# A change to a kernel

A Trainium2 kernel in Tile. Each change is traced through the code before it is run; then its result is given, and at the end why.

## The inputs

From the reference program:

~~~python
D_MODEL = 1024
BATCH = 1
SEQ = 1024
DEPTH = 1
MIX_WIDTH = D_MODEL
GLA_WIDTH = MIX_WIDTH // 2
CONV_WIDTH = MIX_WIDTH - GLA_WIDTH
GLA_HEADS = 4
GLA_DV = GLA_WIDTH // GLA_HEADS
GLA_DK = GLA_DV // 2
GLA_KEY_WIDTH = GLA_HEADS * GLA_DK
GATE_RANK = 16
GATE_TAU = 16.0
CHUNK = 64
CONV_GROUPS = 8
CONV_K = 3
D_FF = 2816
EPS = 1e-6
SPLIT_SIZES = (GLA_KEY_WIDTH,
               GLA_KEY_WIDTH,
               GLA_WIDTH,
               GLA_WIDTH,
               GATE_RANK,
               CONV_WIDTH,
               CONV_WIDTH,
               CONV_WIDTH)
SPLIT_POINTS = tuple(int(v) for v in np.cumsum(SPLIT_SIZES)[:-1])
PROJ_WIDTH = int(sum(SPLIT_SIZES))
kernel_name = "hymba_style_gla_shortconv_macaron"
_drawn_inputs = setup_inputs
def setup_inputs(seed: int = 0) -> dict:
    key = jax.random.key(seed)
    ks = jax.random.split(key, 20)
    f32 = jnp.float32
    def nrm(k, shape, fan_in):
        return jax.random.normal(k, shape, f32) * (fan_in ** -0.5)
    def gain(k, shape):
        return 1.0 + 0.02 * jax.random.normal(k, shape, f32)
    return {
        "x": jax.random.normal(ks[0], (BATCH, SEQ, D_MODEL), f32),
        "ffn1_norm": gain(ks[1], (DEPTH, D_MODEL)),
        "ffn1_w_gate": nrm(ks[2], (DEPTH, D_MODEL, D_FF), D_MODEL),
        "ffn1_w_up": nrm(ks[3], (DEPTH, D_MODEL, D_FF), D_MODEL),
        "ffn1_w_down": nrm(ks[4], (DEPTH, D_FF, D_MODEL), D_FF),
        "mix_norm": gain(ks[5], (DEPTH, D_MODEL)),
        "w_in": nrm(ks[6], (DEPTH, D_MODEL, PROJ_WIDTH), D_MODEL),
        "w_a2": nrm(ks[7], (DEPTH, GATE_RANK, GLA_KEY_WIDTH), GATE_RANK),
        "b_a": 0.01 * jax.random.normal(ks[8], (DEPTH, GLA_KEY_WIDTH), f32),
        "gla_out_norm": gain(ks[9], (DEPTH, GLA_DV)),
        "conv_w": nrm(ks[10], (DEPTH, CONV_K, CONV_WIDTH), CONV_K),
        "w_out": nrm(ks[11], (DEPTH, MIX_WIDTH, D_MODEL), MIX_WIDTH),
        "ffn2_norm": gain(ks[12], (DEPTH, D_MODEL)),
        "ffn2_w_gate": nrm(ks[13], (DEPTH, D_MODEL, D_FF), D_MODEL),
        "ffn2_w_up": nrm(ks[14], (DEPTH, D_MODEL, D_FF), D_MODEL),
        "ffn2_w_down": nrm(ks[15], (DEPTH, D_FF, D_MODEL), D_FF),
        "final_norm": gain(ks[16], (D_MODEL,)),
    }
def setup_inputs(seed=0):
    import zlib
    import numpy as np
    out = dict(_drawn_inputs(seed))
    spreads = {}
    factors = {'ffn1_norm': 4.558,
     'b_a': 23.446,
     'gla_out_norm': 34.388,
     'ffn2_norm': 8.0,
     'final_norm': 8.177}
    for name, (base, spread) in spreads.items():
        noise = np.random.default_rng([zlib.crc32(name.encode()), seed]).standard_normal(out[name].shape)
        drawn = base * np.exp(spread * noise) if base else spread * noise
        out[name] = __import__('jax').numpy.asarray(drawn.astype(out[name].dtype))
    for name, factor in factors.items():
        out[name] = (out[name] * factor).astype(out[name].dtype)
    return out
~~~

## The kernel

This version passes the check below. Lines that stand in the diff are not repeated here, as marked.

~~~python
from contextlib import ExitStack
import numpy as np
import concourse.bass as bass
import concourse.tile as tile
from concourse import mybir
from concourse._compat import with_exitstack
F32 = mybir.dt.float32
F32R = mybir.dt.float32r
I32 = mybir.dt.int32
AF = mybir.ActivationFunctionType
ALU = mybir.AluOpType
P = 128
D = 1024
T = 1024
KT = D // P
NT = T // P
HALF = 512
DFF = 2816
NG = DFF // 256
H = 4
DK = 64
LEVELS = (64, 32, 16, 8, 4, 2, 1)
EPS = 1e-6
TAU = 16.0
GRP = {"q": 0, "k": 1, "g": 2, "u": 4, "b": 6, "c": 8}
@with_exitstack
def trunk(ctx: ExitStack, tc: tile.TileContext, a, out):
    nc = tc.nc
    ctx.enter_context(nc.allow_non_contiguous_dma(reason="small layouts"))
    cp = ctx.enter_context(tc.tile_pool(name="cp", bufs=1))
    xp = ctx.enter_context(tc.tile_pool(name="xp", bufs=1))
    hp = ctx.enter_context(tc.tile_pool(name="hp", bufs=4))
    rp = ctx.enter_context(tc.tile_pool(name="rp", bufs=3))
    wp = ctx.enter_context(tc.tile_pool(name="wp", bufs=8))
    gp = ctx.enter_context(tc.tile_pool(name="gp", bufs=8))
    mp = ctx.enter_context(tc.tile_pool(name="mp", bufs=6))
    sp = ctx.enter_context(tc.tile_pool(name="sp", bufs=2))
    pp = ctx.enter_context(tc.tile_pool(name="pp", bufs=8, space=bass.MemoryType.PSUM))
    uid = [0]
    def nm(s):
        uid[0] += 1
        return f"{s}_{uid[0]}"
    def bank(s):
        return pp.tile([P, 512], F32, tag="ps", name=nm(s))
    def gl(s, dt=F32):
        return gp.tile([P, 1024], dt, tag="g", name=nm(s))
    def md(s, dt=F32):
        return mp.tile([P, 1024], dt, tag="m", name=nm(s))
    xs = []
    for t in range(NT):
        xs.append(xp.tile([P, D], F32, tag=f"x{t}", name=f"x{t}"))
    def load_x(t):
        nc.sync.dma_start(out=xs[t], in_=a["x"][t * P:(t + 1) * P, :])
    def load_gain(name):
        g = md("gain")
        nc.gpsimd.dma_start(out=g, in_=a[name].partition_broadcast(P))
        return g
    ident = cp.tile([P, P], F32, name="ident")
    nc.scalar.dma_start(out=ident, in_=a["ident"])
    nhalf = cp.tile([P, 4], F32, name="nhalf")
    nc.vector.memset(nhalf, -0.5)
    def split(src, hi, lo):
        nc.scalar.copy(hi, src)
        nc.vector.tensor_tensor(lo, src, hi.bitcast(F32), op=ALU.subtract)
    def load_unit(src):
# ... lines 66 to 77 stand in the diff
        r = sp.tile([P, 4], F32, tag="rs", name=nm("rs"))
        nc.gpsimd.tensor_tensor(r[:, :n], ms[:, :n], nhalf[:, :n], op=ALU.pow)
        return r
    def normed(t, gain):
        xn = md("xn")
        ss = sp.tile([P, 4], F32, tag="ss", name=nm("ss"))
        nc.scalar.activation(xn, xs[t], AF.Square, accum_out=ss[:, 0:1])
# ... lines 85 to 94 stand in the diff
            ps = bank("tp")
            for k in range(4):
                kk = 4 * j + k
# ... lines 98 to 112 stand in the diff
        return ps
    def down(t, acts, wds, scale):
        for dh in range(2):
# ... lines 116 to 162 stand in the diff
        split(ra, wa[:, :, 0:16], wa[:, :, 16:32])
        ps = bank("alr")
        i = 0
        for k in range(KT):
# ... lines 167 to 311 stand in the diff
            for c in range(2):
                for p in range(2):
# ... lines 314 to 324 stand in the diff
            po = bank("o")
            for p in range(2):
                if not first:
                    o = p * 512 + c * P
                    nc.tensor.matmul(po[:, p * 256:(p + 1) * 256], qi[:, o:o + P], state[:, p, :],
# ... lines 330 to 337 stand in the diff
                for h in range(H):
                    p0, p = DK * (h % 2), h // 2
                    pv = pst[p0:p0 + DK, p * P:(p + 1) * P]
                    nc.tensor.matmul(pv, kt[:, c * 256 + h * DK:c * 256 + (h + 1) * DK],
                                     v[:, h * P:(h + 1) * P], start=True, stop=True)
                for h in range(H):
                    p0, p = DK * (h % 2), h // 2
                    pv = pst[p0:p0 + DK, p * P:(p + 1) * P]
# ... lines 346 to 413 stand in the diff
    nc.vector.memset(ones, 1.0)
    masks = cp.tile([P, len(LEVELS), 64], I32, name="masks")
    nc.scalar.dma_start(out=masks, in_=a["masks"])
    ind = cp.tile([P, 2], F32, name="ind")
    nc.scalar.dma_start(out=ind, in_=a["ind"])
    w_a2 = cp.tile([32, 256], F32, name="w_a2")
    for i in range(2):
        nc.scalar.dma_start(out=w_a2[16 * i:16 * i + 16, :], in_=a["w_a2"])
    b_a = cp.tile([P, 2], F32, name="b_a")
    nc.scalar.dma_start(out=b_a, in_=a["b_a"])
    gon = cp.tile([P, 1], F32, name="gon")
    nc.scalar.dma_start(out=gon, in_=a["gla_out_norm"])
# ... lines 426 to 465 stand in the diff
def _constants():
    j = np.arange(P)[:, None]
    masks = np.zeros((P, len(LEVELS), 64), np.int32)
    for li, s in enumerate(LEVELS):
        i = (np.arange(64) // s) * 2 * s
        masks[:, li, :] = (j >= i[None]) & (j < i[None] + s)
    ind = np.zeros((P, 2), np.float32)
    ind[:DK, 0] = 1
    ind[DK:, 1] = 1
    return {"ident": np.eye(P, dtype=np.float32), "masks": masks, "ind": ind}
def kernel(**inputs):
    import concourse.bacc as bacc
    from concourse.bass_utils import run_bass_kernel_spmd
    i = {k: np.asarray(v) for k, v in inputs.items()}
    w = i["w_in"][0]
    fm = np.concatenate([w[:, 0:512], w[:, 1024:1536], w[:, 1552:3088]], axis=1)
    arr = {
        "x": i["x"].reshape(T, D),
        "ffn1_norm": i["ffn1_norm"].reshape(D),
        "mix_norm": i["mix_norm"].reshape(D),
        "ffn2_norm": i["ffn2_norm"].reshape(D),
        "final_norm": i["final_norm"].reshape(D),
        "ffn1_w_gate": _cut(i["ffn1_w_gate"][0], 4, 256),
        "ffn1_w_up": _cut(i["ffn1_w_up"][0], 4, 256),
        "ffn1_w_down": i["ffn1_w_down"][0],
        "ffn2_w_gate": _cut(i["ffn2_w_gate"][0], 4, 256),
        "ffn2_w_up": _cut(i["ffn2_w_up"][0], 4, 256),
        "ffn2_w_down": i["ffn2_w_down"][0],
        "w_fm": _cut(fm, 4, 256),
        "w_v": _cut(w[:, 512:1024], 2, 512)[0],
        "w_a1": w[:, 1536:1552].reshape(KT, P, 16).transpose(1, 0, 2),
        "w_a2": i["w_a2"][0],
        "b_a": i["b_a"].reshape(2, P).T,
        "gla_out_norm": i["gla_out_norm"].reshape(P, 1),
        "conv_w": i["conv_w"][0].reshape(3, 4, P).transpose(2, 1, 0),
        "w_out": i["w_out"][0],
    }
    arr.update(_constants())
    arr = {k: np.ascontiguousarray(v) for k, v in arr.items()}
    nc = bacc.Bacc("TRN2", target_bir_lowering=False, num_devices=1)
    aps = {k: nc.dram_tensor(f"in_{k}", v.shape, mybir.dt.from_np(v.dtype), kind="ExternalInput").ap()
           for k, v in arr.items()}
    out = nc.dram_tensor("out_0", (T, D), F32, kind="ExternalOutput").ap()
    with tile.TileContext(nc) as tc:
        trunk(tc, aps, out)
    r = run_bass_kernel_spmd(nc, [{f"in_{k}": v for k, v in arr.items()}], core_ids=[0])
    return r.results[0]["out_0"].reshape(i["x"].shape)
~~~

## The check

Each version is built for the chip and then run in the instruction-level simulator with its race detector on. The run must end, and the outputs must be finite and agree with the reference within bounds. A version can fail by a data race, a semaphore race, a deadlock, NaN or inf, wrong values, a read of memory that it has not written, or a refusal by the build. The simulator fills memory that was never written with NaN and refuses most reads of bytes that still belong to an earlier tile. Tile gives a tile its slot at its first write; tiles of one tag take their slots in the order in which the code first writes them, while other ready work may be reordered; a deadlock over slots is found when the kernel is built.

## Change 1, to the kernel above

~~~diff
--- before.py
+++ after.py
@@ -66,12 +66,47 @@
         raw = rp.tile([P, 1024], F32, tag="raw", name=nm("raw"))
         nc.sync.dma_start(out=raw, in_=src)
         return raw
-    def weight(src, pool=None):
-        raw = load_unit(src)
-        mk = pool or (lambda s, dt: wp.tile([P, 1024], dt, tag="w", name=nm(s)))
-        hi, lo = mk("whi", F32R), mk("wlo", F32R)
-        split(raw, hi, lo)
-        return hi, lo
+    todo = list(order(a))
+    ready, used = [], {"w": 0, "g": 0}
+    cap = {"w": 4, "g": 2}
+    def ahead(n=1):
+        for _ in range(n):
+            if not todo or used[todo[0][0]] >= cap[todo[0][0]]:
+                return
+            tag, src = todo.pop(0)
+            used[tag] += 1
+            raw = load_unit(src)
+            mk = gl if tag == "g" else lambda s, dt: wp.tile([P, 1024], dt, tag="w", name=nm(s))
+            hi, lo = mk("whi", F32R), mk("wlo", F32R)
+            split(raw, hi, lo)
+            ready.append((tag, hi, lo))
+    def take(n):
+        while len(ready) < n:
+            k = len(ready)
+            ahead()
+            assert len(ready) > k
+        us = ready[:n]
+        del ready[:n]
+        return us
+    def retire(us):
+        for u in us:
+            used[u[0]] -= 1
+    clock, later = [0.0], []
+    def spawn(gen, wait=0.0):
+        later.append([clock[0] + wait, gen])
+    def tick(us):
+        ahead()
+        clock[0] += us
+        for e in list(later):
+            if e[0] <= clock[0]:
+                w = next(e[1], None)
+                if w is None:
+                    later.remove(e)
+                else:
+                    e[0] = clock[0] + w
+    def finish():
+        while later:
+            tick(100.0)
     def rstd_of(ss, n, width):
         ms = sp.tile([P, 4], F32, tag="ms", name=nm("ms"))
         nc.vector.tensor_scalar(ms[:, :n], ss[:, :n], 1.0 / width, EPS, op0=ALU.mult, op1=ALU.add)
@@ -85,10 +120,13 @@
         r = rstd_of(ss, 1, D)
         nc.vector.scalar_tensor_tensor(xn, xs[t], r[:, 0:1], gain, op0=ALU.mult, op1=ALU.mult)
         return xn
-    def norm_tile(t, gain, hs):
+    def new_h(hs):
+        hs.append(tuple(hp.tile([P, KT, HALF], F32R, tag="h", name=nm("h")) for _ in range(2)))
+    def norm_tile(t, gain, hs, wait=5.0):
         xn = normed(t, gain)
-        if t % 4 == 0:
-            hs.append(tuple(hp.tile([P, KT, HALF], F32R, tag="h", name=nm("h")) for _ in range(2)))
+        yield wait
+        if len(hs) == t // 4:
+            new_h(hs)
         hi, lo = hs[t // 4]
         c0 = (t % 4) * P
         for j in range(2):
@@ -98,15 +136,14 @@
                 nc.tensor.transpose(ps[:, k * P:(k + 1) * P], xn[:, kk * P:(kk + 1) * P], ident)
             v = ps.rearrange("p (k c) -> p k c", k=4)
             split(v, hi[:, 4 * j:4 * j + 4, c0:c0 + P], lo[:, 4 * j:4 * j + 4, c0:c0 + P])
-    def passes(st, mv):
-        return ((st[0], mv[0]), (st[0], mv[1]), (st[1], mv[0]))
+    PASSES = ((0, 0), (0, 1), (1, 0))
     def proj(units, f, h):
         ps = bank("pj")
         n = 0
         for kh in range(2):
-            w = [u.rearrange("p (k c) -> p k c", k=4) for u in units[kh]]
+            w = [u.rearrange("p (k c) -> p k c", k=4) for u in units[kh][1:]]
             for k in range(4):
-                for i, j in ((0, 0), (0, 1), (1, 0)):
+                for i, j in PASSES:
                     nc.tensor.matmul(ps, w[i][:, k, f * P:(f + 1) * P], h[j][:, 4 * kh + k, :],
                                      start=(n == 0), stop=(n == 23))
                     n += 1
@@ -116,47 +153,52 @@
             ps = bank("dn")
             n, last = 0, 3 * len(acts) - 1
             for (st, wd) in zip(acts, wds):
-                for i, j in ((0, 0), (0, 1), (1, 0)):
-                    nc.tensor.matmul(ps, st[i], wd[j][:, dh * 512:(dh + 1) * 512],
+                for i, j in PASSES:
+                    nc.tensor.matmul(ps, st[i], wd[1 + j][:, dh * 512:(dh + 1) * 512],
                                      start=(n == 0), stop=(n == last))
                     n += 1
             xv = xs[t][:, dh * 512:(dh + 1) * 512]
             nc.vector.scalar_tensor_tensor(xv, ps, scale, xv, op0=ALU.mult, op1=ALU.add)
-    def ffn(wg, wu, wd, hs, after):
-        for g in range(NG):
-            sg, act = {}, {}
-            def gate(n):
-                sg[n] = md("sg")
-                for f in range(2):
-                    ps = proj(ug, f, hs[n])
-                    nc.scalar.activation(sg[n][:, f * 512:(f + 1) * 512], ps, AF.Silu)
-            def up(n):
-                for f in range(2):
-                    ps = proj(uu, f, hs[n])
-                    sv = sg[n][:, f * 512:(f + 1) * 512]
-                    nc.vector.tensor_tensor(sv, ps, sv, op=ALU.mult)
-                act[n] = gl("ahi", F32R), gl("alo", F32R)
-                split(sg[n], *act[n])
-            ug = [weight(wg[g, kh]) for kh in range(2)]
-            if g > 0:
-                gate(0)
-                gate(1)
-            uu = [weight(wu[g, kh]) for kh in range(2)]
-            for n in range(2):
-                if g == 0:
-                    gate(n)
-                up(n)
-            ud = [weight(wd[(2 * g + f) * P:(2 * g + f + 1) * P, :], gl) for f in range(2)]
-            for t in range(NT):
-                n, c = t // 4, (t % 4) * P
-                down(t, [tuple(z[:, f * 512 + c:f * 512 + c + P] for z in act[n]) for f in range(2)], ud, 0.5)
-                if g == NG - 1:
-                    after(t)
-    def group(name, i=0):
-        gi = GRP[name] + i
-        return [weight(a["w_fm"][gi, kh]) for kh in range(2)]
+    def ffn(g, hs, after):
+        sg, act = {}, {}
+        def gate(n):
+            sg[n] = md("sg")
+            for f in range(2):
+                ps = proj(ug, f, hs[n])
+                nc.scalar.activation(sg[n][:, f * 512:(f + 1) * 512], ps, AF.Silu)
+                tick(5.2)
+        def up(n):
+            for f in range(2):
+                ps = proj(uu, f, hs[n])
+                sv = sg[n][:, f * 512:(f + 1) * 512]
+                nc.vector.tensor_tensor(sv, ps, sv, op=ALU.mult)
+                if f == 1:
+                    act[n] = gl("ahi", F32R), gl("alo", F32R)
+                    split(sg[n], *act[n])
+                tick(5.2)
+        ug = take(2)
+        if g > 0:
+            gate(0)
+            gate(1)
+            retire(ug)
+        uu = take(2)
+        for n in range(2):
+            if g == 0:
+                gate(n)
+            up(n)
+        if g == 0:
+            retire(ug)
+        retire(uu)
+        ud = take(2)
+        for t in range(NT):
+            n, c = t // 4, (t % 4) * P
+            down(t, [tuple(z[:, f * 512 + c:f * 512 + c + P] for z in act[n]) for f in range(2)], ud, 0.5)
+            if after is not None:
+                spawn(after(t))
+            tick(2.6)
+        retire(ud)
     def project_decay(h):
-        ra = cp.tile([P, KT, 16], F32, tag="ra", name=nm("ra"))
+        ra = sp.tile([P, KT, 16], F32, tag="cu", name=nm("ra"))
         nc.scalar.dma_start(out=ra, in_=a["w_a1"])
         wa = wp.tile([P, KT, P], F32R, tag="w", name=nm("wa"))
         nc.gpsimd.memset(wa.bitcast(F32), 0.0)
@@ -167,145 +209,165 @@
             for j in range(2):
                 nc.tensor.matmul(ps, wa[:, k, :], h[j][:, k, :], start=(i == 0), stop=(i == 2 * KT - 1))
                 i += 1
-        al = gl("al")
-        nc.scalar.copy(al[0:32, 0:512], ps[0:32, :])
-        z = gl("z")
+        z = gl("b")
+        al = z[0:32, 512:1024]
+        nc.scalar.copy(al, ps[0:32, :])
+        yield z
         for p in range(2):
             pz = bank("z")
-            nc.tensor.matmul(pz, w_a2[:, p * P:(p + 1) * P], al[0:32, 0:512], start=True, stop=True)
+            nc.tensor.matmul(pz, w_a2[:, p * P:(p + 1) * P], al, start=True, stop=True)
             nc.scalar.activation(z[:, p * 512:(p + 1) * 512], pz, AF.Identity, bias=b_a[:, p:p + 1])
         e = gl("e")
         nc.scalar.activation(e, z, AF.Abs)
         nc.scalar.activation(e, e, AF.Exp, scale=-1.0)
         nc.scalar.activation(e, e, AF.Ln, bias=1.0)
-        nc.vector.scalar_tensor_tensor(z, z, 0.0, e, op0=ALU.min, op1=ALU.subtract)
-        b = gl("b")
+        nc.vector.scalar_tensor_tensor(e, z, 0.0, e, op0=ALU.min, op1=ALU.subtract)
         for c in range(8):
             o = slice(c * P, (c + 1) * P)
-            nc.vector.tensor_tensor_scan(b[:, o], ones, z[:, o], 0.0, op0=ALU.mult, op1=ALU.add)
-        return b
+            nc.vector.tensor_tensor_scan(z[:, o], ones, e[:, o], 0.0, op0=ALU.mult, op1=ALU.add)
+        yield z
     def project_fm(name, h):
         dst = gl(name)
-        u = group(name)
+        u = take(2)
         for f in range(2):
             ps = proj(u, f, h)
             if name == "q":
                 nc.scalar.mul(dst[:, f * 512:(f + 1) * 512], ps, DK ** -0.5)
             else:
                 nc.scalar.copy(dst[:, f * 512:(f + 1) * 512], ps)
+            tick(5.2)
+        retire(u)
         return dst
     def project_v(vs, h):
         vs += [md("v") for _ in range(2)]
         pss = [bank("v") for _ in range(4)]
         for kq in range(4):
-            u = weight(a["w_v"][kq])
+            u = take(1)
             for t in range(4):
                 for k in range(2):
                     kk = 2 * kq + k
-                    for i, j in ((0, 0), (0, 1), (1, 0)):
-                        nc.tensor.matmul(pss[t], h[i][:, kk, t * P:(t + 1) * P], u[j][:, k * 512:(k + 1) * 512],
+                    for i, j in PASSES:
+                        nc.tensor.matmul(pss[t], h[i][:, kk, t * P:(t + 1) * P], u[0][1 + j][:, k * 512:(k + 1) * 512],
                                          start=(kk == 0 and i == 0 and j == 0), stop=(kk == KT - 1 and i == 1))
-        for t in range(4):
-            nc.scalar.copy(vs[t // 2][:, (t % 2) * 512:(t % 2 + 1) * 512], pss[t])
+            retire(u)
+            if kq == 3:
+                for t in range(4):
+                    nc.scalar.copy(vs[t // 2][:, (t % 2) * 512:(t % 2 + 1) * 512], pss[t])
+            tick(5.2)
     def project_g(sg, h):
         for i in range(2):
-            u = group("g", i)
+            u = take(2)
             s = md("g")
             for f in range(2):
                 ps = proj(u, f, h)
                 nc.scalar.activation(s[:, f * 512:(f + 1) * 512], ps, AF.Silu)
+                tick(5.2)
+            retire(u)
             sg.append(s)
-            yield
-    def short_conv(zs, h, n):
-        for i in range(2):
-            uc = group("c", i)
-            cu = []
-            for f in range(2):
-                t = sp.tile([P, 514], F32, tag="cu", name=nm("cu"))
-                ps = proj(uc, f, h)
-                nc.scalar.copy(t[:, 2:514], ps)
-                cu.append(t)
-            yield
-            uu = group("u", i)
-            z = md("z")
-            for f in range(2):
-                ft = 2 * i + f
-                ps = proj(uu, f, h)
-                t = cu[f]
-                nc.vector.tensor_tensor(t[:, 2:514], ps, t[:, 2:514], op=ALU.mult)
-                if n == 0:
-                    nc.gpsimd.memset(t[:, 0:2], 0.0)
-                    nc.gpsimd.tensor_copy(carry[:, ft, :], t[:, 512:514])
-                else:
-                    nc.gpsimd.tensor_copy(t[:, 0:2], carry[:, ft, :])
-                zv = z[:, f * 512:(f + 1) * 512]
-                nc.vector.tensor_scalar_mul(zv, t[:, 2:514], conv_w[:, ft, 2:3])
-                for j in (1, 0):
-                    nc.vector.scalar_tensor_tensor(zv, t[:, j:j + 512], conv_w[:, ft, j:j + 1], zv,
-                                                   op0=ALU.mult, op1=ALU.add)
-            yield
-            ub = group("b", i)
-            for f in range(2):
-                ps = proj(ub, f, h)
-                zv = z[:, f * 512:(f + 1) * 512]
-                nc.vector.tensor_tensor(zv, ps, zv, op=ALU.mult)
-            zs.append(z)
-            yield
-    def hsplit(src):
-        hi = hp.tile([P, KT, HALF], F32R, tag="h", name=nm("act"))
-        v = hi.rearrange("p k c -> p (k c)")
-        for i in range(2):
-            split(src[i], v[:, i * 1024:(i + 1) * 1024], v[:, 2048 + i * 1024:2048 + (i + 1) * 1024])
-        return hi
+    def short_conv(z, i, h, n):
+        uc = take(2)
+        cu = []
+        for f in range(2):
+            t = sp.tile([P, 514], F32, tag="cu", name=nm("cu"))
+            ps = proj(uc, f, h)
+            nc.scalar.copy(t[:, 2:514], ps)
+            cu.append(t)
+            tick(5.2)
+        retire(uc)
+        uu = take(2)
+        for f in range(2):
+            ft = 2 * i + f
+            ps = proj(uu, f, h)
+            t = cu[f]
+            nc.vector.tensor_tensor(t[:, 2:514], ps, t[:, 2:514], op=ALU.mult)
+            if n == 0:
+                nc.gpsimd.memset(t[:, 0:2], 0.0)
+                nc.gpsimd.tensor_copy(carry[:, ft, :], t[:, 512:514])
+            else:
+                nc.gpsimd.tensor_copy(t[:, 0:2], carry[:, ft, :])
+            zv = z[:, f * 512:(f + 1) * 512]
+            nc.vector.tensor_scalar_mul(zv, t[:, 2:514], conv_w[:, ft, 2:3])
+            for j in (1, 0):
+                nc.vector.scalar_tensor_tensor(zv, t[:, j:j + 512], conv_w[:, ft, j:j + 1], zv,
+                                               op0=ALU.mult, op1=ALU.add)
+            tick(5.2)
+        retire(uu)
+        ub = take(2)
+        for f in range(2):
+            ps = proj(ub, f, h)
+            zv = z[:, f * 512:(f + 1) * 512]
+            nc.vector.tensor_tensor(zv, ps, zv, op=ALU.mult)
+            tick(5.2)
+        retire(ub)
+    def parts(src, i, hi, lo):
+        split(src[i], hi[i], lo[i])
+    def in_h(name):
+        t = hp.tile([P, 4, 1024], F32R, tag="h", name=nm(name))
+        return [t[:, i, :] for i in range(2)], [t[:, 2 + i, :] for i in range(2)]
     def gla_scores(at, q, k, b):
         at += [gl("at") for _ in range(2)]
         for t in at:
             nc.gpsimd.memset(t, 0.0)
-        for li, s in enumerate(LEVELS):
-            yield
-            nb = 512 // s
-            z = gl("zz")
-            def blk(t):
-                return t.rearrange("p (n s) -> p n s", s=2 * s)
-            zb, bb = blk(z), blk(b)
-            nc.vector.tensor_tensor(zb, bb, bb[:, :, s - 1:s].to_broadcast([P, nb, 2 * s]), op=ALU.subtract)
-            for (lo_, sc, src) in ((0, -1.0, k), (s, 1.0, q)):
-                zv = zb[:, :, lo_:lo_ + s]
-                nc.scalar.activation(zv, zv, AF.Exp, scale=sc / TAU)
-                nc.vector.tensor_tensor(zv, zv, blk(src)[:, :, lo_:lo_ + s], op=ALU.mult)
-            pss = [bank("sc") for _ in range(2)]
-            for m in range(8):
+        zq = gl("zq")
+        nc.gpsimd.memset(zq, 0.0)
+        prev = None
+        for li, s in enumerate(LEVELS + (None,)):
+            if prev is not None:
+                pz, ps_, pli = prev
+                pss = [bank("sc") for _ in range(2)]
+                for m in range(8):
+                    o = (m % 4) * P
+                    nc.tensor.matmul(pss[m // 4][:, o:o + P], pz[:, m * P:(m + 1) * P], zq[:, m * P:(m + 1) * P],
+                                     start=True, stop=True)
+            if s is not None:
+                z = gl("zz")
+                def blk(t):
+                    return t.rearrange("p (n s) -> p n s", s=2 * s)
+                zb, bb = blk(z), blk(b)
+                nc.gpsimd.tensor_tensor(zb, bb, bb[:, :, s - 1:s].to_broadcast([P, 512 // s, 2 * s]),
+                                        op=ALU.subtract)
+                nc.scalar.activation(zb[:, :, 0:s], zb[:, :, 0:s], AF.Exp, scale=-1.0 / TAU)
+                nc.scalar.activation(zb[:, :, s:], zb[:, :, s:], AF.Exp, scale=1.0 / TAU)
+                yield 5.0
+            if prev is not None:
+                for p in range(2):
+                    dst = at[p].rearrange("p (m n s) -> p m n s", m=8, s=2 * ps_)[:, :, :, ps_:]
+                    src = pss[p].rearrange("p (m n s) -> p m n s", m=8, s=ps_)
+                    msk = masks[:, pli:pli + 1, :].to_broadcast([P, 8, 64]).rearrange("p m (n s) -> p m n s", s=ps_)
+                    nc.vector.copy_predicated(dst, msk, src)
+            if s is not None:
+                nc.vector.tensor_tensor(zb[:, :, 0:s], zb[:, :, 0:s], blk(k)[:, :, 0:s], op=ALU.mult)
                 for hh in range(2):
-                    p0, o = DK * hh, (m % 2) * 512 + (m // 2) * P
-                    zc = z[p0:p0 + DK, o:o + P]
-                    rhs = zc.rearrange("p (n s) -> p n s", s=2 * s)[:, :, s:2 * s]
-                    nc.tensor.matmul(pss[hh][:, m * 64:(m + 1) * 64], zc, rhs, start=True, stop=True)
-            for hh in range(2):
-                dst = at[hh].rearrange("p (m n s) -> p m n s", m=8, s=2 * s)[:, :, :, s:2 * s]
-                src = pss[hh].rearrange("p (m n s) -> p m n s", m=8, s=s)
-                msk = masks[:, li:li + 1, :].to_broadcast([P, 8, 64]).rearrange("p m (n s) -> p m n s", s=s)
-                nc.vector.copy_predicated(dst, msk, src)
-    def gla_prepare(q, k, b):
+                    pr = slice(DK * hh, DK * hh + DK)
+                    def second(t):
+                        return t[pr].rearrange("p (m n s) -> p m n s", m=8, s=2 * s)[:, :, :, s:]
+                    dst = zq[pr].rearrange("p (m h n s) -> p m h n s", m=8, h=2, s=s)[:, :, hh]
+                    nc.vector.tensor_tensor(dst, second(z), second(q), op=ALU.mult)
+                prev = (z, s, li)
+                yield 5.0
+    def gla_prepare(r, q, k, b):
+        bc = b.rearrange("p (n s) -> p n s", s=P)
+        dec = sp.tile([P, 8], F32, tag="dec", name=nm("dec"))
+        nc.scalar.activation(dec, bc[:, :, P - 1:P].rearrange("p n s -> p (n s)"), AF.Exp, scale=1.0 / TAU)
+        kd = gl("kd")
+        kc = kd.rearrange("p (n s) -> p n s", s=P)
+        nc.gpsimd.tensor_tensor(kc, bc, bc[:, :, P - 1:P].to_broadcast([P, 8, P]), op=ALU.subtract)
         qk = gl("qk")
         nc.vector.tensor_tensor(qk, q, k, op=ALU.mult)
+        qi = b
+        nc.scalar.activation(qi, b, AF.Exp, scale=1.0 / TAU)
+        yield 5.0
         pd = bank("dg")
         for c in range(4):
             for p in range(2):
                 o = p * 512 + c * P
                 nc.tensor.matmul(pd[:, c * H + 2 * p:c * H + 2 * p + 2], qk[:, o:o + P], ind, start=True, stop=True)
+        nc.scalar.activation(kd, kd, AF.Exp, scale=-1.0 / TAU)
+        nc.vector.tensor_tensor(qi, qi, q, op=ALU.mult)
+        nc.vector.tensor_tensor(kd, kd, k, op=ALU.mult)
         dg = sp.tile([P, 16], F32, tag="dg", name=nm("dg"))
         nc.vector.tensor_copy(dg, pd[:, 0:16])
-        bc = b.rearrange("p (n s) -> p n s", s=P)
-        dec = sp.tile([P, 8], F32, tag="dec", name=nm("dec"))
-        nc.scalar.activation(dec, bc[:, :, P - 1:P].rearrange("p n s -> p (n s)"), AF.Exp, scale=1.0 / TAU)
-        qi = gl("qi")
-        nc.scalar.activation(qi, b, AF.Exp, scale=1.0 / TAU)
-        nc.vector.tensor_tensor(qi, qi, q, op=ALU.mult)
-        kd = gl("kd")
-        kc = kd.rearrange("p (n s) -> p n s", s=P)
-        nc.vector.tensor_tensor(kc, bc, bc[:, :, P - 1:P].to_broadcast([P, 8, P]), op=ALU.subtract)
-        nc.scalar.activation(kd, kd, AF.Exp, scale=-1.0 / TAU)
-        nc.vector.tensor_tensor(kd, kd, k, op=ALU.mult)
+        yield 5.0
         kt = gl("kt")
         for cc in range(2):
             ps = bank("kt")
@@ -314,11 +376,11 @@
                     o = p * 512 + (2 * cc + c) * P
                     nc.tensor.transpose(ps[:, (2 * c + p) * P:(2 * c + p + 1) * P], kd[:, o:o + P], ident)
             nc.scalar.copy(kt[:, cc * 512:(cc + 1) * 512], ps)
-        return dg, dec, qi, kt
+        r += [dg, dec, qi, kt]
+        yield 5.0
     def gla_chunks(os_, n, at, prep, vs):
         dg, dec, qi, kt = prep
         for c in range(4):
-            yield
             v = vs[c // 2][:, (c % 2) * 512:(c % 2 + 1) * 512]
             first = n == 0 and c == 0
             last = n == 1 and c == 3
@@ -330,8 +392,8 @@
                                      start=True, stop=False)
                 for hh in range(2):
                     h = 2 * p + hh
-                    j = (2 * c + p) * P
-                    nc.tensor.matmul(po[:, h * P:(h + 1) * P], at[hh][:, j:j + P], v[:, h * P:(h + 1) * P],
+                    j = (2 * c + hh) * P
+                    nc.tensor.matmul(po[:, h * P:(h + 1) * P], at[p][:, j:j + P], v[:, h * P:(h + 1) * P],
                                      start=first, stop=first or hh == 1)
             if not last:
                 pst = bank("st")
@@ -346,68 +408,96 @@
                     sv = state[p0:p0 + DK, p, (h % 2) * P:(h % 2 + 1) * P]
                     nc.vector.scalar_tensor_tensor(sv, sv, dec[p0:p0 + DK, p * 4 + c:p * 4 + c + 1], pv,
                                                    op0=ALU.mult, op1=ALU.add)
-            ot = gl("o")
-            o = ot[:, 0:512]
+            if c % 2 == 0:
+                os_.append(gl("o"))
+            o = os_[c // 2][:, (c % 2) * 512:(c % 2 + 1) * 512]
             ss = sp.tile([P, 4], F32, tag="ss", name=nm("ss"))
             for h in range(H):
                 hs_ = slice(h * P, (h + 1) * P)
                 nc.vector.scalar_tensor_tensor(o[:, hs_], v[:, hs_], dg[:, c * H + h:c * H + h + 1], po[:, hs_],
                                                op0=ALU.mult, op1=ALU.add)
-                nc.scalar.activation(ot[:, 512 + h * P:512 + (h + 1) * P], o[:, hs_], AF.Square,
-                                     accum_out=ss[:, h:h + 1])
+                nc.scalar.activation(po[:, hs_], o[:, hs_], AF.Square, accum_out=ss[:, h:h + 1])
             r = rstd_of(ss, 4, P)
             ov = o.rearrange("p (h d) -> p h d", h=H)
             nc.vector.tensor_tensor(ov, ov, r.unsqueeze(2).to_broadcast([P, H, P]), op=ALU.mult)
-            os_.append(o)
-    def gla_gate(os_, sg):
-        for c in range(4):
-            pt = bank("ot")
-            for h in range(H):
-                nc.tensor.transpose(pt[:, h * P:(h + 1) * P], os_[c][:, h * P:(h + 1) * P], ident)
-            for i in range(2):
-                sv = sg[i].rearrange("p (h c) -> p h c", h=2)[:, :, c * P:(c + 1) * P]
-                nc.vector.scalar_tensor_tensor(sv, pt[:, i * 256:(i + 1) * 256].rearrange("p (h c) -> p h c", h=2),
-                                               gon[:, 0:1], sv, op0=ALU.mult, op1=ALU.mult)
-        return sg
-    def out_proj(n, part, act):
-        av = act.rearrange("p k c -> p (k c)")
+            yield 5.0
+    def gla_gate(os_, sg, c):
+        pt = bank("ot")
+        for h in range(H):
+            o = (c % 2) * 512 + h * P
+            nc.tensor.transpose(pt[:, h * P:(h + 1) * P], os_[c // 2][:, o:o + P], ident)
         for i in range(2):
-            wo = [weight(a["w_out"][(4 * part + 2 * i + f) * P:(4 * part + 2 * i + f + 1) * P, :]) for f in range(2)]
+            sv = sg[i].rearrange("p (h c) -> p h c", h=2)[:, :, c * P:(c + 1) * P]
+            nc.vector.scalar_tensor_tensor(sv, pt[:, i * 256:(i + 1) * 256].rearrange("p (h c) -> p h c", h=2),
+                                           gon[:, 0:1], sv, op0=ALU.mult, op1=ALU.mult)
+    def out_proj(n, part, act, after=None):
+        for i in range(2):
+            wo = take(2)
             for t in range(4):
                 acts = []
                 for f in range(2):
-                    o = (2 * i + f) * 512 + t * P
-                    acts.append((av[:, o:o + P], av[:, 2048 + o:2048 + o + P]))
+                    o = f * 512 + t * P
+                    acts.append((act[0][i][:, o:o + P], act[1][i][:, o:o + P]))
                 down(4 * n + t, acts, wo, 1.0)
-            yield
-    def mix(n, h):
-        b = project_decay(h)
-        k, q = project_fm("k", h), project_fm("q", h)
-        at, vs, zs, sg, os_ = [], [], [], [], []
-        def attention():
-            yield from gla_scores(at, q, k, b)
-            yield
-            prep = gla_prepare(q, k, b)
-            yield from gla_chunks(os_, n, at, prep, vs)
-        def projections():
-            project_v(vs, h)
-            yield
-            yield from short_conv(zs, h, n)
-            yield from project_g(sg, h)
-        att, pro = attention(), projections()
-        for _ in pro:
-            next(att, None)
-            next(att, None)
-        return att, zs, sg, os_
+                if after is not None and i == 1:
+                    spawn(after(4 * n + t))
+                tick(2.6)
+            retire(wo)
+    def attention(n, r):
+        yield 0.0
+        yield from gla_scores(r["at"], r["q"], r["k"], r["b"])
+        yield from gla_prepare(r["prep"], r["q"], r["k"], r["b"])
+        yield from gla_chunks(r["o"], n, r["at"], r["prep"], r["v"])
+        while len(r["g"]) < 2:
+            yield 0.0
+        for c in range(4):
+            gla_gate(r["o"], r["g"], c)
+            if c % 2:
+                yield 2.6
+        hi, lo = r["room"]()
+        for i in range(2):
+            parts(r["g"], i, hi, lo)
+            if i == 0:
+                yield 2.6
+        r["act"] = hi, lo
+    def conv_parts(r):
+        yield 5.0
+        hi, lo = in_h("z")
+        for i in range(2):
+            parts(r["z"], i, hi, lo)
+            if i == 0:
+                yield 5.0
+        r["zact"] = hi, lo
+    def mix(n, h, front):
+        r = {x: [] for x in ("at", "prep", "v", "z", "g", "o")}
+        def conv(i):
+            r["z"].append(md("z"))
+            short_conv(r["z"][i], i, h, n)
+        if front:
+            conv(0)
+        dec = project_decay(h)
+        next(dec)
+        r["k"] = project_fm("k", h)
+        r["b"] = next(dec)
+        r["q"] = project_fm("q", h)
+        spawn(attention(n, r))
+        project_v(r["v"], h)
+        if not front:
+            conv(0)
+        conv(1)
+        project_g(r["g"], h)
+        return r
     for t in range(4):
         load_x(t)
     gain = load_gain("ffn1_norm")
     hs = []
     for t in range(4):
-        norm_tile(t, gain, hs)
+        spawn(norm_tile(t, gain, hs))
+    finish()
     for t in range(4, NT):
         load_x(t)
-        norm_tile(t, gain, hs)
+        spawn(norm_tile(t, gain, hs))
+    finish()
     state = cp.tile([P, 2, 256], F32, name="state")
     nc.vector.memset(state, 0.0)
     ones = cp.tile([P, P], F32, name="ones")
@@ -426,40 +516,67 @@
     conv_w = cp.tile([P, 4, 3], F32, name="conv_w")
     nc.scalar.dma_start(out=conv_w, in_=a["conv_w"])
     carry = cp.tile([P, 4, 2], F32, name="carry")
-    hm, box = [], {}
-    def after1(t):
+    hm, hf, box = [], [], {}
+    def to_mix(t):
         if t == 0:
             box["gain"] = load_gain("mix_norm")
-        norm_tile(t, box["gain"], hm)
-    ffn(a["ffn1_w_gate"], a["ffn1_w_up"], a["ffn1_w_down"], hs, after1)
-    att, zs, sg, os_ = mix(0, hm[0])
-    for _ in att:
-        pass
-    z0 = hsplit(zs)
-    o0 = hsplit(gla_gate(os_, sg))
-    att, zs, sg, os_ = mix(1, hm[1])
-    z1 = hsplit(zs)
-    for part, act in ((1, z0), (0, o0)):
-        for _ in out_proj(0, part, act):
-            next(att, None)
-    for _ in att:
-        pass
-    gain = load_gain("ffn2_norm")
-    hf = []
-    o1 = hsplit(gla_gate(os_, sg))
+        yield from norm_tile(t, box["gain"], hm)
+    for g in range(NG):
+        ffn(g, hs, to_mix if g == NG - 1 else None)
+    m0 = mix(0, hm[0], False)
+    m0["room"] = lambda: in_h("o")
+    spawn(conv_parts(m0))
+    m1 = mix(1, hm[1], True)
+    m1["room"] = lambda: ([gl("o", F32R) for _ in range(2)], [gl("o", F32R) for _ in range(2)])
+    spawn(conv_parts(m1))
+    out_proj(0, 1, m0["zact"])
+    out_proj(0, 0, m0["act"])
+    def to_ffn2(t):
+        if t == 0:
+            box["gain"] = load_gain("ffn2_norm")
+        yield from norm_tile(t, box["gain"], hf)
     for t in range(4):
-        norm_tile(t, gain, hf)
-    for part, act in ((1, z1), (0, o1)):
-        for _ in out_proj(1, part, act):
-            pass
-    for t in range(4, NT):
-        norm_tile(t, gain, hf)
-    def after2(t):
+        spawn(to_ffn2(t), 5.0 * t)
+    out_proj(1, 1, m1["zact"])
+    assert "act" in m1
+    out_proj(1, 0, m1["act"], to_ffn2)
+    def last(t):
         if t == 0:
             box["gain"] = load_gain("final_norm")
+        yield 0.0
         y = normed(t, box["gain"])
         nc.sync.dma_start(out=out[t * P:(t + 1) * P, :], in_=y)
-    ffn(a["ffn2_w_gate"], a["ffn2_w_up"], a["ffn2_w_down"], hf, after2)
+    for g in range(NG):
+        ffn(g, hf, last if g == NG - 1 else None)
+    finish()
+def order(a):
+    def ffn(i):
+        for g in range(NG):
+            yield from (("w", a[f"ffn{i}_w_{w}"][g, kh]) for w in ("gate", "up") for kh in range(2))
+            yield from (("g", a[f"ffn{i}_w_down"][(2 * g + f) * P:(2 * g + f + 1) * P, :]) for f in range(2))
+    def group(name, i=0):
+        return (("w", a["w_fm"][GRP[name] + i, kh]) for kh in range(2))
+    def conv(i):
+        for name in "cub":
+            yield from group(name, i)
+    def out():
+        for kt in (4, 5, 6, 7, 0, 1, 2, 3):
+            yield "w", a["w_out"][kt * P:(kt + 1) * P, :]
+    yield from ffn(1)
+    for n in range(2):
+        if n == 1:
+            yield from conv(0)
+        yield from group("k")
+        yield from group("q")
+        yield from (("w", a["w_v"][kq]) for kq in range(4))
+        if n == 0:
+            yield from conv(0)
+        yield from conv(1)
+        yield from group("g", 0)
+        yield from group("g", 1)
+    yield from out()
+    yield from out()
+    yield from ffn(2)
 def _cut(w, kper, cols):
     n = w.shape[1] // cols
     return w.reshape(KT // kper, kper, P, n, cols).transpose(3, 0, 2, 1, 4).reshape(n, KT // kper, P, kper * cols)
~~~

### Trace

1. Hunk by hunk.
   - First hunk: `weight` becomes the queue `todo`/`ready`/`used`, with `cap = {"w": 4, "g": 2}` and `ahead`, `take`, `retire`, `spawn`, `tick`. It touches tags "w", "g" and "raw".
   - `norm_tile` becomes a generator, with `new_h` on tag "h".
   - `proj`, `down` and `ffn` take units as (tag, hi, lo), and `ffn` calls `tick`.
   - `project_decay`: `ra` moves to `sp` tag "cu", `al` lives inside `z`, and the scan writes back into `z`. `wa` stays in `wp` tag "w".
   - `project_v`, `project_g` and `short_conv` take units from the queue.
   - GLA: scores are pipelined with `zq`, subtractions go to gpsimd, `qi` reuses `b`, two chunks share one `o` tile, and squares go into `po`.
   - The driver, `mix`, `attention`, `out_proj` and `order` are rewritten.

2. Unit indexing. A unit is `(tag, hi, lo)`. `proj` uses `units[kh][1:]`, `down` uses `wd[1 + j]`, and `project_v` uses `u[0][1 + j]`. In each case index 0 of the pair is hi, which matches `PASSES`.

3. Does `order` agree with the takes? FFN takes gate 2, up 2, down 2 per g, as `order` yields them. For n=0, `mix` takes k, q, four v, conv(0), conv(1), g0, g1; for n=1, conv(0) comes first. Each conv takes c, u, b, as `"cub"` does. `out` yields row blocks 4..7 and then 0..3, matching parts 1 and 0. The sequence agrees.

4. New operands. `nc.gpsimd.tensor_tensor(zb, bb, ...)` and the `kc` subtraction use SBUF tiles only, so the ban on GpSimd reaching PSUM is respected. The Square into `po[:, hs_]` is an fp32 ScalarE write to PSUM, a 4-byte dtype as the Trainium skill's PSUM page requires. The earlier reader of `po[:, hs_]`, the `scalar_tensor_tensor`, is a tracked dependency.

5. `al = z[0:32, 512:1024]` shares bytes with the output of p=1. At p=0 the activation writes columns 0:512, leaving `al` intact. At p=1 the matmul reads `al` before the activation overwrites it, and that activation reads the matmul's `pz`. The data order is sound.

6. `qi = b` overwrites `b`. The earlier readers are `dec`, `kc` and all `gla_scores` steps, which precede it in code, so Tile tracks the WAR. In `gla_scores`, the score matmuls now take the full `zq`. Its head half `hh` occupies only partitions `DK*hh..`, and the rest stay zero from `memset(zq, 0.0)`, so contracting over 128 rows keeps heads separate. `at[p]` with `j = (2 * c + hh) * P` matches m = 2c+hh in `at[p]`'s `(m n s)` layout. Values look consistent.

7. Slots of tag "w". `wp` is `bufs=8`. The first hunk starts at line 66 on both sides, so the pool line is unchanged. Each "w" unit is two tiles, and `cap["w"] = 4` lets 4 × 2 = 8 tiles be held. `wa = wp.tile([P, KT, P], F32R, tag="w", ...)` is one more tile in the same tag, not counted in `used`. Question: can `wa` come up while four unretired units hold all eight slots?

8. Run the queue by hand into the first `mix`.
   - End of g=9, down loop: `used["w"]` was 0 after `retire(uu)` plus whatever was prefetched. Its ticks bring gate10 and up10 in, so w=4. The head is then down10, blocked by g=2 until `retire(ud)`.
   - g=10, `ug = take(2)`. The ticks of `gate(0)` load both down10 units (g=0→2). The ticks of `gate(1)` see k0 at the head with w=4 and load nothing. `retire(ug)` gives w=2.
   - `uu = take(2)`. The two ticks of `up(0)` load k0 and k1, so w=4. Those of `up(1)` load nothing. `retire(uu)` gives w=2.
   - `ud = take(2)` takes the two down10 units; `ready` = k0, k1.
   - Down loop: the tick at t=0 loads q0 (w=3), at t=1 loads q1 (w=4), and t=2..7 load nothing.
   - `mix(0, hm[0], False)`: `front` is False, so `conv(0)` is skipped and `project_decay` runs at once. No `take` or `retire` of a "w" unit lies between.
   So k0, k1, q0, q1 hold eight tiles, written before `wa` in code order.

9. Could earlier tiles leave more room? The previous occupants (up10's tiles) were released so that q0 and q1 could be placed; after that all eight slots belong to k and q. `nc.gpsimd.memset(wa.bitcast(F32), 0.0)` is the first write of `wa`, so it needs one of those eight back. A release needs all readers of that tile done, and the last readers are the `proj` matmuls in `project_fm("k", h)` and `project_fm("q", h)`, both after `next(dec)`.

10. May the scheduler run the k matmuls ahead of `wa`? They do not read `wa`. But they write `bank("pj")`, tag "ps". `project_decay` takes `bank("alr")` in the same tag, and its first write is the matmul on `wa[:, k, :]`, earlier in code. Tiles of one tag are first written in code order, so the k bank cannot be written before the "alr" bank. The chain is: `wa` waits for a k or q slot; that slot waits for k (or q) matmuls; those wait for "alr" to be written first; "alr" waits for `wa`. The cycle closes on itself, and no schedule avoids it. A second lock is the "g" tag: `z`'s first write `nc.scalar.copy(al, ps[0:32, :])` precedes that of k's `dst`.

11. The second `mix`, for comparison, runs `conv(0)` first. During `ub`, the count is ub's 2 plus k0, k1, and `retire(ub)` leaves 2 with no tick before `project_decay`. There `wa` finds room, since ub's matmuls come earlier in code. Only n=0 is trapped.

12. Other places, briefly. `ra` in tag "cu" (512 bytes against 2056) has two slots and is read before the conv tiles at n=0. The GLA "g" tiles peak at b, k, q, two `at`, `zq` and two `zz`, which is eight, with `e` gone; this fits. `to_mix` for t=0..3 spans two or three ticks each, so `hm[0]` is filled before `mix(0)`.

13. Weighing. Indices, operands and in-place reuse hold on the printed lines. The "w" tag is oversubscribed by one at the first `project_decay`, on every schedule, and the tag order of the PSUM banks removes the only escape. The build is expected to find this cycle over slots before any value is computed, so the forecast is a deadlock.

Verdict before the run: it deadlocks (chance of passing: 5 in 100).

### Result

The version deadlocked.

~~~text
DeadlockException: Deadlock detected!
Tile wa_644_4684 (needed by I-4685, InstMemset from kernel.py::204) is waiting for a slot of tag 'w' of pool 'wp' (bufs=8); all of that tag's slots are held by whi_560_4292, whi_566_4328, whi_575_4406, whi_585_4438, wlo_561_4293, wlo_567_4329, wlo_576_4407, wlo_586_4439.
Tile raw_675_4932 (needed by I-4933, InstDMACopy from kernel.py::67) is waiting for a slot of tag 'raw' of pool 'rp' (bufs=3); all of that tag's slots are held by raw_659_4834, raw_663_4866, raw_672_4902.
If the tiles on a line above must be live at the same time, raise bufs= for their tag or give some of them another tag.
  line 626, in kernel: with tile.TileContext(nc) as tc:
~~~

## Trying a fix

Steps 8 to 10 found it: `wa_644` waits for tag 'w', whose eight holders are the `whi`/`wlo` tiles of k0, k1, q0 and q1; `raw_675` queues behind. `wa` needs a slot outside that queue; tag "m" has equal 4 KiB slots and room at both calls.

~~~diff
--- before.py
+++ after.py
@@ -201,5 +201,5 @@
         ra = sp.tile([P, KT, 16], F32, tag="cu", name=nm("ra"))
         nc.scalar.dma_start(out=ra, in_=a["w_a1"])
-        wa = wp.tile([P, KT, P], F32R, tag="w", name=nm("wa"))
+        wa = mp.tile([P, KT, P], F32R, tag="m", name=nm("wa"))
         nc.gpsimd.memset(wa.bitcast(F32), 0.0)
         split(ra, wa[:, :, 0:16], wa[:, :, 16:32])
~~~

Only queue units remain in "w", at most eight tiles. At the first `project_decay` two pending `xn` tiles hold "m" slots, so `wa` makes three of six; at the second only the new conv `z` should be live. No space is added. The risk is a second fault hidden by this one: slots of "h" or "g", or values in the rewritten scores. Counts by hand fit in both tags. Chance of passing: 82 in 100.

The patched version passed the check.

The pass confirms that `wa` finds an "m" slot at both calls and that no second fault was hidden, so the score values hold. It does not confirm the live counts in the forecast. The patch cures the fault and keeps the whole prefetch; it gives up only one "m" slot while `wa` lives. The patched version was not run on a chip, and no hunk was tested alone.

## Why change 1 failed

The rule comes from the check's statement and the message: when every slot of a tag is held, a new tile gets one only after an earlier holder is released, and that release waits for the holder's last use. A cap that fills a tag exactly can therefore leave nothing for a tile that it does not count. That is a deadlock when the uses that would free a slot cannot run before the new tile is written. Here those uses are the k and q matmuls, whose "pj" banks may not be written before the "alr" bank, and the "alr" matmuls read `wa`.

Before the change, `b = project_decay(h)` ran before `project_fm` called `weight`, so `wa` never followed unread k or q weights.

On a chip. The build stops while the instructions are being ordered, so no program exists and nothing reaches a chip.

The trace in hindsight. The forecast was right, by the true cause. Steps 7 and 8 decided it: the nine-tile count and the prefetch order. Step 8's first bullet is wrong in one detail: gate10's units come in at the two ticks of `up(0)` in g=9, after `retire(ug)`, and the down loop of g=9 brings in only up10's; `used["w"]` is 4 at the start of g=10 either way. Step 10's chain through "alr" is sound on the code, but no run isolates it.

Step 10's "A second lock is the "g" tag" is false: k's weights are released by its matmuls into two "pj" banks, and q's by two more. None of those needs `dst`, and the tag has eight banks, so the order of "g" tiles does not hold the "w" slots. Step 11's count of two units left at the second `mix` holds, though the failing build did not get there. The lines that steps 5, 6 and 12 judged sound stand unchanged in the patched version, which passed.

To carry over. When loads are moved ahead under a cap, look for every tile on the same tag that the cap does not count. At its first write, count in code order the prefetched tiles that are still unread. If they can fill the tag, ask whether their readers can run before the new tile is written.
